# A change to a kernel

A Trainium2 kernel in raw Bass. Each change is traced through the code before it is run; then its result is given, and at the end why.

## The inputs

From the reference program:

~~~python
D_MODEL = 1024
BATCH = 1
SEQ = 256
DEPTH = 2
HEAD_DIM = 64
EPS = 1e-6
N_BRANCH = 3
CONV_WIDTH = D_MODEL
CONV_KERNEL = 31
RET_HEADS = 4
RET_QK_DIM = D_MODEL // RET_HEADS
RET_V_DIM = 2 * RET_QK_DIM
RET_CHUNK = 128
RET_THETA = 10000.0
ATTN_HEADS = D_MODEL // HEAD_DIM
ATTN_KV_HEADS = 4
ATTN_WINDOW = 128
ATTN_BLOCK = 128
ROPE_THETA = 500000.0
ROPE_DIM = HEAD_DIM // 4
IN_SPLITS = (
    2 * CONV_WIDTH,
    CONV_WIDTH,
    RET_HEADS * RET_QK_DIM,
    RET_HEADS * RET_QK_DIM,
    RET_HEADS * RET_V_DIM,
    RET_HEADS * RET_V_DIM,
    ATTN_HEADS * HEAD_DIM,
    ATTN_KV_HEADS * HEAD_DIM,
    ATTN_KV_HEADS * HEAD_DIM,
    ATTN_HEADS * HEAD_DIM,
    N_BRANCH * D_MODEL,
)
IN_WIDTH = sum(IN_SPLITS)
D_MIX = D_MODEL
N_Q_HEADS = 8
N_KV_HEADS = 2
GQA_GROUP = N_Q_HEADS // N_KV_HEADS
D_ATTN = N_Q_HEADS * HEAD_DIM
D_KV = N_KV_HEADS * HEAD_DIM
WINDOW = 128
ATT_BLOCK = 128
N_BUCKETS = 32
MAX_DISTANCE = 128
D_CONV = D_MIX // 4
CONV_WIDTH_2 = 3
def setup_inputs(seed=0):
    out = dict(first_inputs(seed))
    for name, value in second_inputs(seed + 1).items():
        if name != "x":
            out[name + "_2"] = value
    return out
def setup_inputs(seed=0):
    import zlib
    import numpy as np
    out = dict(_drawn_inputs(seed))
    spreads = {}
    factors = {'conv_b': 4.766,
     'conv_ln_g': 7.603,
     'conv_ln_b': 8.0,
     'q_norm_g': 8.0,
     'k_norm_g': 8.0,
     'attn_sink': 8.0,
     'norm1_g_2': 6.029,
     'norm2_g_2': 8.0,
     'q_norm_g_2': 8.0,
     'k_norm_g_2': 8.0,
     'attn_sink_2': 22.073,
     'sgu_b_2': 8.0,
     'out_norm_g_2': 6.944}
    for name, (base, spread) in spreads.items():
        noise = np.random.default_rng([zlib.crc32(name.encode()), seed]).standard_normal(out[name].shape)
        drawn = base * np.exp(spread * noise) if base else spread * noise
        out[name] = __import__('jax').numpy.asarray(drawn.astype(out[name].dtype))
    for name, factor in factors.items():
        out[name] = (out[name] * factor).astype(out[name].dtype)
    return out
~~~

## The kernel

This version passes the check below. Parts that the changes do not touch are left out, as marked.

~~~python
import numpy as np
from contextlib import ExitStack
import concourse.bass as bass
from concourse import mybir
F32 = mybir.dt.float32
F32R = mybir.dt.float32r
U32 = mybir.dt.uint32
ACT = mybir.ActivationFunctionType
ALU = mybir.AluOpType
AX = mybir.AxisListType
P = 128
DEPTH = 2
D = 1024
KT = D // P
T = 256
# ... lines 16 to 31 left out
def plan_first():
    pl, src = Plan(), []
    def half_units(w, c0):
        for h in (0, 1):
            src.append((w, h * 512, c0, "A"))
    def wide(name, c0, j, w="w_in", row=0):
        src.append((w, row, c0 + 256 * j, "B"))
        pl.add(name, "B", j, 1, 1)
    def half(name, w, c0, j):
        half_units(w, c0 + CH * j)
        pl.add(name, "A", j, 2, 2)
# ... lines 43 to 130 left out
class Steps:
# ... lines 132 to 137 left out
    def wait(self, n=None):
        self.engine.wait_ge(self.sem, self.n if n is None else n)
# ... lines 140 to 142 left out
def arena(nc, base, tag=""):
    at = [base]
    def place(name, shape, dtype=F32, offset=None):
# ... lines 146 to 148 left out
        if offset is None:
# ... lines 150 to 177 left out
def first_layer(nc, env, l, inp):
# ... lines 179 to 185 left out
    pb = arena(nc, env["base"], tag)
    n0, n1 = COFF["cosr"][0], COFF["iota"][0]
    CO, PA = env["const1"], env["par1"]
    pb.at[0] = env["base1"]
# ... lines 190 to 202 left out
    pb = arena(nc, env["ring_end"], tag)
# ... lines 204 to 233 left out
    with ExitStack() as cx:
        psA = cx.enter_context(nc.psum_tensor("f_psA" + tag, [P, 4, CH], F32))
        psS = cx.enter_context(nc.psum_tensor("f_psS" + tag, [P, 4, CH], F32))
        names = """diag_ready acc_read small_ready small_read
# ... lines 238 to 240 left out
            decay_exp dec_arg dec_ready ro_ready r_var r_rstd r_og x_done in_crow in_ada ada_done""".split()
        S = {n: cx.enter_context(nc.semaphore("f_" + n + tag)) for n in names}
# ... lines 243 to 263 left out
        with nc.Block() as block:
            @block.sync
            def _(sp):
                for u in range(NRAW, U1 + NRAW):
                    if u == ADA_FROM - 4:
                        sp.wait_ge(G["c_out"], 16)
                        sp.dma_start(c_row[:, :], inp["c_row"]).then_inc(S["in_crow"], 16)
                    a = ada_tile(u + 1)
                    if a is not None:
# ... lines 273 to 276 left out
                        else:
                            sp.wait_ge(S["ada_done"], a - 1)
                        sp.dma_start(ada[a % 2], inp["ada"][l * HALF_MOD + a, :, :]).then_inc(S["in_ada"], 16)
                    if u == U1:
                        sp.wait_ge(S["ada_done"], HALF_MOD)
# ... lines 282 to 290 left out
                if l == 0:
                    sp.wait_ge(S["x_done"], 4)
                    sp.dma_start(x_dram, Xr[:, :, :]).then_inc(G["x_out"], 16)
            @block.tensor
            def _(pe):
# ... lines 296 to 319 left out
                for s in steps:
# ... lines 321 to 323 left out
                    if kind == "B":
# ... lines 325 to 345 left out
                    elif kind == "A":
# ... lines 347 to 465 left out
            def _(act):
                converted = env["heads"]
                def heads(upto):
                    while converted[0] <= g0 + min(upto, U1 + 1):
# ... lines 470 to 473 left out
                        nc.scalar.activation(w_hi[:, g % NW, :], raw[:, g % NRAW, :], ACT.Copy).then_inc(G["hi_ready"], 1)
# ... lines 475 to 480 left out
                def cast_heads(first, dst, banks):
                    for b in range(banks):
                        act.wait_ge(S["small_ready"], first + b + 1)
                        nc.scalar.activation(dst[:, 2 * b:2 * b + 2, :], psS[:, (first + b) % 4, :].rearrange("p (a n) -> p a n", a=2),
                                             ACT.Copy, scale=0.5).then_inc(S["act_hi"], 1)
                heads(0)
                act.wait_ge(G["in_pa"], 16 * (l + 1))
                for kt in range(KT):
                    act.wait_ge(S["small_ready"], small["norm"] + kt // 2 + 1)
                    nc.scalar.activation(h_hi[:, kt, :], psS[:, (small["norm"] + kt // 2) % 4, (kt % 2) * T:(kt % 2 + 1) * T],
                                         ACT.Copy, scale=par["norm_g"][:, kt:kt + 1]).then_inc(S["h_hi_ready"], 1)
                nc.scalar.activation(par["decay"], par["decay"], ACT.Exp).then_inc(S["decay_exp"], 1)
                asq = 0
                for s in steps:
# ... lines 495 to 521 left out
                    elif name == "out0":
                        act.wait_ge(S["m_sum"], j + 1)
                        act.wait_ge(G["unit_done"], done("g0", 3))
                        nc.scalar.activation(h_hi[:, 2 * j:2 * j + 2, :], mf[:, 2 * j:2 * j + 2, :], ACT.Copy, scale=0.5).then_inc(S["m_hi"], 1)
                    elif name == "final":
                        for t in range(NT):
                            act.wait_ge(S["x_done"], 2 * j + t + 1)
# ... lines 529 to 538 left out
                    elif name == "conv_gate":
                        act.wait_ge(S["conv_p"], 1)
                        act.wait_ge(G["unit_done"], done("out1b", 1))
                        nc.scalar.activation(a_hi[:, :, :], cy[:, :, :], ACT.Copy, scale=0.25).then_inc(S["act_hi"], 1)
                    elif name in ("tq", "tk"):
                        m = small[f"tq{j}" if name == "tq" else "tk"]
                        dst = qT if name == "tq" else kT
                        for b in range(2):
# ... lines 547 to 549 left out
                            nc.scalar.activation(dst[:, k:k + 2, :].rearrange("p a n -> p (a n)"), psS[:, (m + b) % 4, :], ACT.Copy).then_inc(S["small_read"], 1)
                    elif name == "rv":
                        act.wait_ge(G["unit_done"], g0 + s["u"] + s["nu"])
                        for t in range(NT):
                            act.wait_ge(S["acc_read"], n + t)
                            nc.scalar.activation(rv[:, j % 2, t, :], psA[:, (n + t) % 4, :], ACT.Copy).then_inc(S["acc_read"], 1)
# ... lines 556 to 569 left out
                    elif name == "attn_probs":
# ... lines 571 to 575 left out
                        for hh in range(2):
                            nc.scalar.activation(pt[:, hh, :], psS[:, 2 + hh, :], ACT.Copy).then_inc(S["pt_read"], 1)
# ... lines 578 to 612 left out
            def _(dve):
# ... lines 614 to 616 left out
                def modulation(u):
                    a = ada_tile(u)
                    if a is not None:
                        if a == 0:
                            dve.wait_ge(S["in_crow"], 16)
                        dve.wait_ge(S["in_ada"], 16 * (a + 1))
                        V.scalar_tensor_tensor(ada[a % 2], ada[a % 2], 1.0, c_row[:, :], ALU.mult, ALU.mult, accum_out=mod[:, l * HALF_MOD + a:l * HALF_MOD + a + 1]).then_inc(S["ada_done"], 1)
# ... lines 624 to 694 left out
                for s in steps:
# ... lines 696 to 702 left out
                    A = [psA[:, (n + t) % 4, :] for t in range(NT)]
                    if name == "glu_a":
                        dve.wait_ge(S["tanh_ready"], tanh_at[n - 1] + 1)
                        for f in range(2):
                            V.scalar_tensor_tensor(vpad[:, 2 * j + f, PADC:PADC + T], tmp[:, tanh_at[n - 1] % 4, f * T:(f + 1) * T], 1.0,
                                                   A[0][:, f * T:(f + 1) * T], ALU.add, ALU.mult).then_inc(S["acc_read"], 1)
                    elif name == "cgate":
                        dve.wait_ge(S["tanh_ready"], tanh_at[n] + 1)
                        V.scalar_tensor_tensor(cg[:, 2 * j:2 * j + 2, :].rearrange("p a n -> p (a n)"), tmp[:, tanh_at[n] % 4, :], 1.0,
                                               A[0], ALU.add, ALU.mult).then_inc(S["acc_read"], 1)
                    elif name in ("agate", "rgate"):
                        for t in range(NT):
# ... lines 715 to 717 left out
                            V.scalar_tensor_tensor(dst, tmp[:, q % 4, :], 1.0, A[t],
                                                   ALU.add, ALU.mult).then_inc(S["acc_read"], 1)
                    elif name in ("aq", "akv"):
# ... lines 721 to 727 left out
                        for t in range(NT):
# ... lines 729 to 732 left out
                            else:
                                kx = kd[:, t, :].rearrange("p (h c n) -> p h c n", c=2, n=64)
                                x = kx[:, :, 0, :]
                                own.step(V.tensor_copy(av[:, t, :], A[t][:, 256:512]))
                            dve.wait_ge(S["a_rstd"], i + 1)
                            r = ARS[:, 8 * i:8 * i + nh].rearrange("p (h n) -> p h n", n=1).to_broadcast([P, nh, 64])
                            V.tensor_tensor(x, A[t][:, 0:nh * 64].rearrange("p (h n) -> p h n", n=64), r, ALU.mult).then_inc(S["acc_read"], 1)
# ... lines 740 to 747 left out
                    elif name in ("rq", "rk"):
# ... lines 749 to 751 left out
                        x = A[0].rearrange("p (a n) -> p a n", a=2)
# ... lines 753 to 758 left out
                    elif name in ("out0", "out1a", "out1b", "out2"):
# ... lines 760 to 765 left out
                        if name == "out2":
                            V.scalar_tensor_tensor(m, g, 1.0, A[0], ALU.add, ALU.mult).then_inc(S["acc_read"], 1)
                        else:
                            w = part[:, j % 2, :]
                            V.scalar_tensor_tensor(w, g, 1.0, A[0], ALU.add, ALU.mult).then_inc(S["acc_read"], 1)
# ... lines 771 to 876 left out
                    elif name == "final":
                        dve.wait_ge(G["in_x"], 16 * (l + 2))
                        for t in range(NT):
                            x = Xr[:, t, j * CH:(j + 1) * CH]
                            V.tensor_tensor(x, A[t], x, ALU.add).then_inc(S["x_done"], 1)
                    if s["nu"] and u_tap0 <= s["u"] < u_tap1:
                        known = 2 * TAPS * (j + 1 if name == "glu_a" else j if name == "glu_b" else 4)
                        taps(min(known, int(taps_total * sum(tap_share[:s["u"] + s["nu"] - u_tap0]) / sum(tap_share))))
# ... lines 885 to 895 left out
def persistent(nc, env, cx, inp):
    pb = arena(nc, (nc.sbuf_base + 31) // 32 * 32)
# ... lines 898 to 923 left out
    names = "raw0 raw1 raw2 raw3 hi_ready lo_ready unit_done in_x x_out x_sq x_eps x_sum x_rstd in_id in_co in_pa c_out bias_out".split()
# ... lines 925 to 944 left out
NE = 128
BIAS_N = 384
def plan_second():
    pl, src = Plan(), []
    def half_units(w, c0):
        for h in (0, 1):
            src.append((w, h * 512, c0, "A"))
    def narrow(name, c0, kind):
        src.append(("w_in_2", 0, c0, "B"))
        pl.add(name, kind, 0, 1, 1)
    def out_unit(name, c, *slots):
        src.append(("w_out_2", 512 if name == "outb" else 0, CH * c, "A"))
        pl.add(name, "H", c, 1, *slots)
    half_units("w_in_2", 0)
    pl.add("q", "A", 0, 2, 2)
    half_units("w_in_2", 512)
    pl.add("kvsu", "A", 0, 2, 2)
# ... lines 962 to 964 left out
    narrow("ch", 1280, "B")
    pl.add("scores", "T", 0)
    narrow("cc", 1536, "B")
    pl.add("scores", "T", 1)
    pl.add("probs", "T", 0)
    narrow("cb", 1792, "B")
# ... lines 971 to 1001 left out
MODS = 48
def prepare(nc, env, inp):
    G, Xr, xss = env["G"], env["X"], env["xss"]
    CO, PA = env["const1"], env["par1"]
    pb = arena(nc, env["base1"])
# ... lines 1007 to 1016 left out
    with ExitStack() as cx:
        psb = cx.enter_context(nc.psum_tensor("p_psb", [P, CH], F32))
        names = "in_c in_rel c_tanh_ready c_sum c_ready neg_row half_set bias_mm bias_rows".split()
        S = {n: cx.enter_context(nc.semaphore("p_" + n)) for n in names}
# ... lines 1021 to 1069 left out
def second_mixer(nc, env, l, inp):
# ... lines 1071 to 1079 left out
    pb = arena(nc, env["base"], tag)
# ... lines 1081 to 1087 left out
    pb = arena(nc, env["peer_at"], tag)
# ... lines 1089 to 1101 left out
    pb = arena(nc, env["par2_at"] + 896, tag)
# ... lines 1103 to 1118 left out
    with ExitStack() as cx:
        psA = cx.enter_context(nc.psum_tensor("s_psA" + str(l), [P, 4, CH], F32))
        psS = cx.enter_context(nc.psum_tensor("s_psS" + str(l), [P, 4, CH], F32))
        names = """in_caus in_bias g1_ready g1_read diag_ready acc_read small_ready small_read
# ... lines 1123 to 1125 left out
            x_done""".split()
        S = {n: cx.enter_context(nc.semaphore("s_" + n + str(l))) for n in names}
# ... lines 1128 to 1134 left out
        with nc.Block() as block:
            @block.sync
            def _(sp):
# ... lines 1138 to 1149 left out
                sp.wait_ge(S["x_done"], 4)
                sp.dma_start(x_dram, Xr[:, :, :]).then_inc(G["x_out"], 16)
            @block.tensor
            def _(pe):
# ... lines 1154 to 1173 left out
                for s in steps:
# ... lines 1175 to 1177 left out
                    if kind in "BC":
# ... lines 1179 to 1181 left out
                        for f in range(2):
                            for kt in range(KT):
                                c = kt * 256
                                if kind == "B":
# ... lines 1186 to 1192 left out
                    elif kind == "A":
# ... lines 1194 to 1290 left out
            def _(act):
                converted = env["heads"]
                def heads(upto):
                    while converted[0] <= g0 + min(upto, U2 - 1):
# ... lines 1295 to 1297 left out
                        nc.scalar.activation(w_hi[:, g % NW, :], raw[:, g % NRAW, :], ACT.Copy).then_inc(G["hi_ready"], 1)
# ... lines 1299 to 1305 left out
                for name, j in ACT2:
# ... lines 1307 to 1319 left out
                    elif name == "g1":
                        for b in range(2):
                            act.wait_ge(S["g1_ready"], b + 1)
                            nc.scalar.activation(g1[:, b * CH:(b + 1) * CH], psS[:, 2 + b, :], ACT.Copy).then_inc(S["g1_read"], 1)
# ... lines 1324 to 1335 left out
                    elif name == "probs":
# ... lines 1337 to 1339 left out
                        for hh in range(2):
                            nc.scalar.activation(pt[:, hh, :], psS[:, 2 + hh, 0:384], ACT.Copy).then_inc(S["pt_read"], 1)
# ... lines 1342 to 1351 left out
                    elif name == "conv_hi":
                        act.wait_ge(S["c_n"], 1)
                        for k in range(2):
                            nc.scalar.activation(a_hi[:, 4 + k, :], cy[:, k, :], ACT.Copy, scale=par["gain"][:, 4 + k:5 + k]).then_inc(S["a_hi_ready"], 1)
# ... lines 1356 to 1359 left out
                    elif name == "sgu_t":
                        act.wait_ge(S["small_ready"], small["ts"] + 1)
                        for kk in range(2):
                            nc.scalar.activation(a_hi[:, 6 + kk, :], psS[:, small["ts"] % 4, kk * T:(kk + 1) * T], ACT.Copy,
                                                 scale=par["gain"][:, 6 + kk:7 + kk]).then_inc(S["a_hi_ready"], 1)
                    elif name == "attn_t":
                        for i in range(2):
                            act.wait_ge(S["small_ready"], small["ta"] + i + 1)
                            for kk in range(2):
                                kt = 2 * i + kk
                                nc.scalar.activation(a_hi[:, kt, :], psS[:, (small["ta"] + i) % 4, kk * T:(kk + 1) * T], ACT.Copy,
                                                     scale=par["gain"][:, kt:kt + 1]).then_inc(S["a_hi_ready"], 1)
                    elif name == "out":
                        if j == 1:
                            for i in range(RING):
                                act.wait_ge(Q["raw" + str(i)], 16)
                                nc.scalar.activation(q_hi[:, i, :], q_raw[:, i, :], ACT.Copy).then_inc(Q["hi_ready"], 1)
                        for t in range(NT):
                            act.wait_ge(S["x_done"], 2 * j + t + 1)
# ... lines 1379 to 1412 left out
            def _(dve):
# ... lines 1414 to 1448 left out
                for name, j in DVE2:
# ... lines 1450 to 1459 left out
                    A = [psA[:, ((n_out[j] if name == "out" else n) + t) % 4, :] for t in range(NT)]
                    if name in ("q", "kvsu"):
# ... lines 1462 to 1468 left out
                        for t in range(NT):
# ... lines 1470 to 1473 left out
                            else:
                                kx = kd[:, t, :].rearrange("p (h c n) -> p h c n", c=2, n=64)
                                x = kx[:, :, 0, :]
                                own.step(V.tensor_copy(av[:, t, :], A[t][:, P:2 * P]))
                                own.step(V.tensor_copy(su[:, t, :], A[t][:, 256:512]))
                            dve.wait_ge(S["a_rstd"], i + 1)
                            r = ARS[:, at[i]:at[i] + nh].rearrange("p (h n) -> p h n", n=1).to_broadcast([P, nh, 64])
                            V.tensor_tensor(x, A[t][:, 0:nh * 64].rearrange("p (h n) -> p h n", n=64), r, ALU.mult).then_inc(S["acc_read"], 1)
# ... lines 1482 to 1488 left out
                    elif name == "sv":
                        x = A[0].rearrange("p (g n) -> p g n", n=64)
# ... lines 1491 to 1495 left out
                    elif name == "ch":
                        V.tensor_copy(ch[:, :, :].rearrange("p a n -> p (a n)"), A[0]).then_inc(S["acc_read"], 1)
# ... lines 1498 to 1500 left out
                    elif name == "cc":
                        dve.wait_ge(S["const_ready"], 2)
                        V.tensor_tensor(zp[:, :, 2:T + 2], A[0].rearrange("p (a n) -> p a n", a=2), ch[:, :, :], ALU.mult).then_inc(S["acc_read"], 1)
# ... lines 1504 to 1517 left out
                    elif name == "cb":
                        y = cy[:, :, :].rearrange("p a n -> p (a n)")
                        V.tensor_tensor(y, A[0], y, ALU.mult).then_inc(S["acc_read"], 1)
# ... lines 1521 to 1582 left out
                        dve.wait_ge(S["y_rstd"], 2)
                        for t in range(NT):
                            V.tensor_scalar(ya[:, t, :], ya[:, t, :], YRS[:, t:t + 1], None, ALU.mult).then_inc(S["y_n"], 1)
                    elif name == "attn_t":
                        for i in range(2):
                            dve.wait_ge(S["a_hi_ready"], 6 + 2 * i)
                            for kk in range(2):
                                kt = 2 * i + kk
                                ins = V.scalar_tensor_tensor(a_lo[:, kt, :], psS[:, (small["ta"] + i) % 4, kk * T:(kk + 1) * T], par["gain"][:, kt:kt + 1],
                                                             a_hi[:, kt, :].bitcast(F32), ALU.mult, ALU.subtract)
                                ins.then_inc(S["small_read"], 1) if kk else own.step(ins)
                    elif name == "out":
                        for t in range(NT):
                            c = slice(j * CH, (j + 1) * CH)
                            w = tmp[:, 2 * j + t, :]
                            V.tensor_tensor(w, A[t], g1[:, c], ALU.mult).then_inc(S["acc_read"], 1)
                            dve.wait_ge(S["acc_read"], n_out[j] + t + 1)
                            V.tensor_tensor(Xr[:, t, c], Xr[:, t, c], w, ALU.add).then_inc(S["x_done"], 1)
        env["rests"][0] = g0 + U2
        clear(nc, S)
# ... lines 1603 to 1623 stand in the diff
    norm_no = env["norm_no"] = env["norm_no"] + 1
    tag = str(l)
    more = l < DEPTH - 1
    Xr, ident, xss, RS, mod, GS2 = env["X"], env["ident"], env["xss"], env["rstd"], env["mods"][l], env["gain2"]
    SH2 = mod[:, 24:32]
# ... lines 1629 to 1635 stand in the diff
    hot_at = pb.at[0]
    hot1 = pb("e_hot1", [P, HOTS, GROUP, NE])
    hot2 = pb("e_hot2", [P, HOTS, GROUP, NE])
    assert pb.at[0] == env["peer_at"]
    raw, hi, lo = env["peer_ring"]
    A_at = pb.at[0] = env["ring_at"]
    A = pb("e_a", [P, NE, T])
    assert pb.at[0] <= nc.sbuf_usable_end, (pb.at[0], nc.sbuf_usable_end)
    diag = pb("e_diag", [P, NT, P], offset=hot_at)
    hv = pb("e_hv", [P, KT, T], offset=A_at)
    after = arena(nc, B_at + NT * D * 4, tag)
    c_row = after("e_crow", [P, D])
    ada = [after("e_ada0", [P, D]), after("e_ada1", [P, D])]
    gact = after("e_gact", [P, 2, T])
    g_hi = after("e_ghi", [P, 2, T], F32R)
    g_lo = after("e_glo", [P, 2, T], F32R)
    assert after.at[0] <= env["peer_at"]
    used = arena(nc, env["par2_at"] + 896, tag)
    prod = used("e_prod", [P, NT, D])
    gate = used("e_gate", [P, D])
    sq = used("e_sq", [P, 4, CH])
    FREE = -(-(used.at[0] - A_at) // (T * 4))
    late = arena(nc, A_at + FIRST * T * 4, str(l))
    keys = late("e_keys", [P, 16, NE])
    qp = late("e_qp", [P, 2, 2, T])
    sc = late("e_sc", [P, 8, 4, NE])
    sc2 = late("e_sc2", [P, 4, NE])
    tv = late("e_tv", [P, 2, NT, 8, 16])
    ti = late("e_ti", [P, 2, NT, 8, 16], U32)
    tf = late("e_tf", [P, 2, NT, 8, 16])
    cand = late("e_cand", [P, NT, 256])
    cand2 = late("e_cand2", [P, NT, 256])
    bv = late("e_bv", [P, NT, 8, 16])
    bp = late("e_bp", [P, NT, 8, 16], U32)
    bx = late("e_bx", [P, 2, NT, 8, 16], U32)
    bf = late("e_bf", [P, 2, NT, 8, 16])
    hots = late("e_hots", [P, 4, 16, 16])
    iv = late("e_iv", [P, 3, NT, P])
    esum = late("e_esum", [P, 16])
    assert late.at[0] <= A_at + NE * T * 4
    with ExitStack() as cx:
# ... lines 1677 to 1688 stand in the diff
                engine.wait_ge(Q["lo_first"], i + 1)
            elif i < BY_POOL:
                engine.wait_ge(S["lo_pool"], i + 1 - RING)
            else:
                engine.wait_ge(S["lo_dve"], i + 1 - BY_POOL)
        with nc.Block() as block:
            @block.sync
            def _(sp):
                n1 = COFF["iota"][0]
                def load(i):
                    if i < ND:
                        src = inp["down"][l * ND + i, :, :]
                    else:
                        src = inp["up"][l * NE + (i - ND), :, :]
                    lo_wait(sp, i - RING)
                    sp.dma_start(raw[:, i % RING, :], src).then_inc(raw_in[i % RING], 16)
                sp.dma_start(keys[:, :, :].rearrange("p g t -> p (g t)"), inp["keys"][l, :, :]).then_inc(S["in_keys"], 16)
# ... lines 1706 to 1712 stand in the diff
                        sp.dma_start(Xr[:, :, :], x_dram).then_inc(G["in_x"], 16)
                    a = next_mod(i) if more else None
                    if a is not None:
                        if a >= 2:
                            sp.wait_ge(S["ada_done"], a - 1)
                        sp.dma_start(ada[a % 2][:, :], inp["ada"][MODS + a, :, :]).then_inc(S["in_ada"], 16)
                    load(i)
                    if more and i in NEXT_LOADS:
                        k = NEXT_LOADS.index(i)
                        if k == 0:
                            sp.wait_ge(S["g_lo_ready"], FREE)
                            sp.dma_start(env["par2"], inp["par2"][l + 1, :, :]).then_inc(G["in_pa"], 16)
                        env["load"](sp, DEPTH * U1 + U2 + k)
                if not more:
                    for n in range(4):
                        c, t = divmod(n, 2)
                        sp.wait_ge(S["x_done"], n + 1)
                        sp.dma_start(x_dram[:, t, c * CH:(c + 1) * CH], Xr[:, t, c * CH:(c + 1) * CH]).then_inc(S["out_x"], 16)
                    sp.wait_ge(S["out_x"], 64)
# ... lines 1732 to 1741 left out
            def _(pe):
                def down(n):
                    lo_wait(pe, n)
                    if n >= 4:
                        pe.wait_ge(S["psd_read"], n - 3)
                    r = n % RING
                    for kt in range(KT):
                        c = slice(kt * P, (kt + 1) * P)
                        if n == 0:
                            pe.wait_ge(S["h_lo_ready"], kt + 1)
                        for i, (w, h) in enumerate(fp32_pieces(hi[:, r, c], lo[:, r, c], h_hi[:, kt, :], h_lo[:, kt, :])):
                            last = nc.tensor.matmul(psD(n), w, h, start=kt == 0 and i == 0, stop=kt == KT - 1 and i == 2)
                    last.then_inc(S["unit_done"], 1)
                def scores(h):
                    pe.wait_ge(S["psd_read"], 2 * h + 2)
                    if h >= 2:
                        pe.wait_ge(S["sc_copied"], h - 1)
                    for t in range(NT):
                        for k in range(2):
                            last = nc.tensor.matmul(psS(h)[:, (2 * t + k) * NE:(2 * t + k + 1) * NE], qp[:, h % 2, k, t * P:(t + 1) * P],
                                                    keys[:, 2 * h + k, :], start=True, stop=True)
                    last.then_inc(S["score_mm"], 1)
                def gates(g):
                    pe.wait_ge(S["hot1_ready"], g + 1)
# ... lines 1766 to 1772 stand in the diff
                    last.then_inc(S["w_mm"], 1)
                def up(x):
                    lo_wait(pe, ND + x)
                    pe.wait_ge(S["g_lo_ready"], x + 1)
                    b, r = x % 2, (ND + x) % RING
                    for t in range(NT):
                        tok = slice(t * P, (t + 1) * P)
                        for i, g, w in ((0, g_hi, hi), (1, g_hi, lo), (2, g_lo, hi)):
                            for c in range(2):
                                last = nc.tensor.matmul(psY(t, c), g[:, b, tok], w[:, r, c * CH:(c + 1) * CH],
                                                        start=x == 0 and i == 0, stop=x == NE - 1 and i == 2)
                    last.then_inc(S["unit_done"], 1)
                pe.wait_ge(S["diag_ready"], NT)
                for b in range(4):
                    for kk in range(2):
                        for t in range(NT):
                            c = 2 * b + kk
                            last = nc.tensor.matmul(ps[:, 4 + b, kk * T + t * P:kk * T + (t + 1) * P], Xr[:, t, c * P:(c + 1) * P], diag[:, t, :],
                                                    start=True, stop=True)
# ... lines 1792 to 1798 left out
                    scores(h - 1)
                down(PQ)
                scores(7)
                for n in range(PQ + 1, PQ + FIRST):
                    down(n)
                pe.wait_ge(S["sc_copied"], 8)
                pe.wait_ge(S["iv_ready"], 1)
                for i in range(3):
                    for t in range(NT):
                        last = nc.tensor.transpose(ps[:, 4 + i, t * P:(t + 1) * P], iv[:, i, t, :], ident[:, :])
                    last.then_inc(S["picks_mm"], 1)
                for g in range(GROUPS):
                    gates(g)
                    n = staged_after(g)
                    if n is not None:
                        down(n)
                for n in range(PQ + FIRST + STAGED, ND):
                    down(n)
                pe.wait_ge(S["psd_read"], ND)
                for c in range(KT):
# ... lines 1819 to 1825 stand in the diff
            def _(act):
                def head(i):
                    act.wait_ge(raw_in[i % RING], 16 * (i // RING + 1))
                    if i >= RING:
                        act.wait_ge(S["unit_done"], i - RING + 1)
                    nc.scalar.activation(hi[:, i % RING, :], raw[:, i % RING, :], ACT.Copy).then_inc(Q["hi_ready"], 1)
                def take(n):
                    act.wait_ge(S["unit_done"], n + 1)
                    x = n - PQ
                    if x < 0:
                        h, k = divmod(n, 2)
                        if h >= 2 and k == 0:
                            act.wait_ge(S["score_mm"], h - 1)
                        ins = nc.scalar.activation(qp[:, h % 2, k, :], psD(n), ACT.Copy)
                    elif x < FIRST:
                        ins = nc.scalar.activation(A[:, x, :], psD(n), ACT.Gelu)
# ... lines 1842 to 1848 stand in the diff
                            act.wait_ge(S["weighted"], w - 1)
                        ins = nc.scalar.activation(gact[:, w % 2, :], psD(n), ACT.Gelu)
                    ins.then_inc(S["psd_read"], 1)
                def scores_out(h):
                    act.wait_ge(S["score_mm"], h + 1)
                    nc.scalar.activation(sc[:, h, :, :].rearrange("p a n -> p (a n)"), psS(h), ACT.Copy).then_inc(S["sc_copied"], 1)
                def gated_last(g):
                    k = GROUP - 1
                    t = g * GROUP + k
                    if g >= HOTS:
                        act.wait_ge(S["w_mm"], g - HOTS + 1)
                    row = hot1[:, g % HOTS, k, :]
# ... lines 1861 to 1876 stand in the diff
                for kt in range(KT):
                    act.wait_ge(S["norm_mm"], kt // 2 + 1)
                    nc.scalar.activation(hv[:, kt, :], ps[:, 4 + kt // 2, (kt % 2) * T:(kt % 2 + 1) * T], ACT.Identity,
                                         scale=GS2[:, kt:kt + 1], bias=SH2[:, kt:kt + 1]).then_inc(S["hv_ready"], 1)
                for n in range(PQ + FIRST):
                    if n == PQ + FIRST - 4:
                        act.wait_ge(S["t_sub"], 1)
                        nc.scalar.activation(iv[:, 2, :, :], iv[:, 2, :, :], ACT.Exp).then_inc(S["t_exp"], 1)
                    take(n)
                    if 3 <= n <= PQ and (n % 2 or n == PQ):
                        scores_out(n // 2 - 1)
                    head(n + RING)
                act.wait_ge(S["picks_copied"], 3)
                nc.scalar.activation(ngT[:, :], gT[:, :].rearrange("p (g k) -> p g k", k=GROUP)[:, :, GROUP - 1], ACT.Copy, scale=-1.0).then_inc(S["neg_ready"], 1)
                act.wait_ge(S["neg_ready"], 1)
                gated_last(0)
                gated_last(1)
# ... lines 1894 to 1900 stand in the diff
                        head(n + RING)
                n = staged_after(GROUPS - 1)
                take(n)
                head(n + RING)
                for n in range(PQ + FIRST + STAGED, ND):
                    take(n)
                    head(n + RING)
                    if n == ND - 2:
                        weighted_head(0)
                weighted_head(1)
                for x in range(NE):
                    if x + 2 < NE:
                        weighted_head(x + 2)
                    if x + RING < NE:
                        head(ND + x + RING)
                    if more and x in (NE - 10, NE - 8):
                        g = env["heads"][0]
                        act.wait_ge(env["raw_in"][g % env["NRAW"]], 16 * (g // env["NRAW"] + 1))
                        nc.scalar.activation(env["w_hi"][:, g % env["NW"], :], env["raw"][:, g % env["NRAW"], :], ACT.Copy).then_inc(G["hi_ready"], 1)
                        env["heads"][0] += 1
                    if x == FREE + 4:
                        act.wait_ge(S["gate_mm"], 1)
                        act.wait_ge(S["g_lo_ready"], FREE)
                        nc.scalar.activation(gate[:, :].rearrange("p (a n) -> p a n", a=2), ps[:, 0:2, :], ACT.Copy).then_inc(S["gate_ready"], 1)
                if more:
                    for n in range(4):
                        c, t = divmod(n, 2)
                        act.wait_ge(S["x_done"], n + 1)
# ... lines 1929 to 1931 left out
            def _(dve):
# ... lines 1933 to 1971 left out
                    own.step(V.tensor_scalar(bx[:, 0, :, h, :], bp[:, :, h, :], 4, None, ALU.logical_shift_right))
                    own.step(V.tensor_scalar(bx[:, 1, :, h, :], bp[:, :, h, :], 15, None, ALU.bitwise_and))
                    own.step(V.tensor_copy(kt4(tf[:, :, :, h, :]), kt4(ti[:, :, :, h, :])))
                    own.wait(own.n - 1)
                    own.link(V.tensor_copy(kt4(bf[:, :, :, h, :]), kt4(bx[:, :, :, h, :])))
                    which = kt4(bf[:, :, :, h, :]).rearrange("p q (s c) -> p q s c", c=1).to_broadcast([P, 4, 16, 16])
                    places = iota[:, 0:16].rearrange("p (q s c) -> p q s c", q=1, s=1).to_broadcast([P, 4, 16, 16])
                    own.link(V.tensor_tensor(hots[:, :, :, :], which, places, ALU.is_equal))
                    num = kt4(tf[:, :, :, h, :]).rearrange("p q (s c) -> p q s c", s=1).to_broadcast([P, 4, 16, 16])
                    own.link(V.tensor_tensor(hots[:, :, :, :], hots[:, :, :, :], num, ALU.mult))
                    own.step(V.tensor_reduce(iv[:, 0:2, :, h * 16:(h + 1) * 16].rearrange("p k t s -> p (k t) s"), hots[:, :, :, :], AX.X, ALU.add))
                def gated(g):
                    if g >= HOTS:
                        dve.wait_ge(S["w_mm"], g - HOTS + 1)
                    for k in range(GROUP - 1):
                        t = g * GROUP + k
                        ins = V.tensor_scalar(hot1[:, g % HOTS, k, :], iota[:, :], i1T[:, t:t + 1], gT[:, t:t + 1], ALU.is_equal, ALU.mult)
                    ins.then_inc(S["hot1_ready"], 1)
                    tokens = slice(g * GROUP, (g + 1) * GROUP)
# ... lines 1991 to 2000 stand in the diff
                        V.tensor_tensor(lo[:, i % RING, :], raw[:, i % RING, :], hi[:, i % RING, :].bitcast(F32), ALU.subtract).then_inc(S["lo_dve"], 1)
                def modulation(i):
                    a = next_mod(i) if more else None
                    if a is not None:
                        if a == 0:
                            dve.wait_ge(S["in_crow"], 16)
                        dve.wait_ge(S["in_ada"], 16 * (a + 1))
                        V.scalar_tensor_tensor(ada[a % 2][:, :], ada[a % 2][:, :], 1.0, c_row[:, :], ALU.mult, ALU.mult,
                                               accum_out=env["mods"][l + 1][:, a:a + 1]).then_inc(S["ada_done"], 1)
                def weigh(n):
                    x = n - PQ
                    dve.wait_ge(S["psd_read"], n + 1)
                    V.tensor_tensor(A[:, x, :], A[:, x, :], gact[:, (x - FIRST - STAGED) % 2, :], ALU.mult).then_inc(S["weighted"], 1)
                def weighted_rest(x):
                    dve.wait_ge(S["g_hi_ready"], x + 1)
                    V.tensor_tensor(g_lo[:, x % 2, :], A[:, x, :], g_hi[:, x % 2, :].bitcast(F32), ALU.subtract).then_inc(S["g_lo_ready"], 1)
                dve.wait_ge(G["x_rstd"], norm_no)
                for t in range(NT):
                    V.tensor_scalar(diag[:, t, :], ident[:, :], RS[:, t:t + 1], None, ALU.mult).then_inc(S["diag_ready"], 1)
                for kt in range(KT):
                    dve.wait_ge(S["hv_ready"], kt + 1)
                    own.link(V.tensor_copy(h_hi[:, kt, :], hv[:, kt, :]))
                    V.tensor_tensor(h_lo[:, kt, :], hv[:, kt, :], h_hi[:, kt, :].bitcast(F32), ALU.subtract).then_inc(S["h_lo_ready"], 1)
                dve.wait_ge(S["in_const"], 16)
                for h in range(8):
                    choose(h)
                    key_numbers(h)
                own.wait()
                best = bv[:, :, :, :].rearrange("p t h s -> p (t h) s")
                e = iv[:, 2, :, :].rearrange("p t (h s) -> p (t h) s", s=16)
                V.tensor_tensor(e, best, best[:, :, 0:1].to_broadcast([P, 16, 16]), ALU.subtract).then_inc(S["t_sub"], 1)
                dve.wait_ge(S["t_exp"], 1)
                own.link(V.tensor_reduce(esum[:, :], e, AX.X, ALU.add))
                own.link(V.reciprocal(esum[:, :], esum[:, :]))
                V.tensor_tensor(e, e, esum[:, :].rearrange("p (a c) -> p a c", c=1).to_broadcast([P, 16, 16]), ALU.mult).then_inc(S["iv_ready"], 1)
                for i, dst in enumerate((i1T, i2T, gT)):
                    dve.wait_ge(S["picks_mm"], i + 1)
                    V.tensor_copy(dst[:, :], ps[:, 4 + i, 0:T]).then_inc(S["picks_copied"], 1)
                dve.wait_ge(S["picks_copied"], 3)
# ... lines 2040 to 2061 stand in the diff
                    modulation(n + 3)
                    if n == ND - 1:
                        weighted_rest(0)
                weighted_rest(1)
                for x in range(NE):
                    if x + 2 < NE:
                        weighted_rest(x + 2)
                    rest(ND + x + RING)
                    modulation(ND + x + 3)
                if more:
                    for _ in range(2):
                        g = env["rests"][0]
                        dve.wait_ge(G["hi_ready"], g + 1)
                        V.tensor_tensor(env["w_lo"][:, g % env["NRAW"], :], env["raw"][:, g % env["NRAW"], :],
                                        env["w_hi"][:, g % env["NW"], :].bitcast(F32), ALU.subtract).then_inc(G["lo_ready"], 1)
                        env["rests"][0] += 1
                dve.wait_ge(S["gate_ready"], 1)
                dve.wait_ge(S["unit_done"], NU)
                dve.wait_ge(G["in_x"], 16 * (DEPTH + 2 + l))
                for n in range(5):
                    if n < 4:
                        c, t = divmod(n, 2)
                        cols = slice(c * CH, (c + 1) * CH)
                        V.tensor_tensor(prod[:, t, cols], psY(t, c), gate[:, cols], ALU.mult).then_inc(S["prod_done"], 1)
                    if n:
                        c, t = divmod(n - 1, 2)
                        cols = slice(c * CH, (c + 1) * CH)
                        dve.wait_ge(S["prod_done"], n)
                        V.tensor_tensor(Xr[:, t, cols], Xr[:, t, cols], prod[:, t, cols], ALU.add).then_inc(S["x_done"], 1)
        clear_sems(nc, Q)
        clear(nc, S)
def program(nc, inp):
    env = dict(xd=inp["out"], bias_rows=inp["bias_rows"])
    with ExitStack() as cx:
# ... lines 2096 to 2099 left out
        for l in range(DEPTH):
            with ExitStack() as layer:
                names = "raw0 raw1 raw2 hi_ready lo_first".split()
# ... lines 2103 to 2106 left out
def unit_array(w, r0, c0, layout):
    tiles, cols = (4, 512) if layout == "A" else (8, 256)
# ... lines 2109 to 2148 left out
def second_arrays(c_2, rel_bias_2, w_ada_2, b_ada_2, norm1_g_2, norm2_g_2, w_in_2, q_norm_g_2, k_norm_g_2, attn_sink_2,
# ... lines 2150 to 2154 left out
    ada = np.empty((DEPTH * MODS, P, D), f)
    par = np.empty((DEPTH, P, P2N), f)
    for l in range(DEPTH):
        for u, (w, r0, c0, layout) in enumerate(SRC2):
            ws2[l * U2 + u] = unit_array(weights[w][l], r0, c0, layout)
        ada[l * MODS:(l + 1) * MODS] = w_ada_2[l].T.reshape(MODS, P, D)
# ... lines 2161 to 2174 left out
    return dict(c=np.tile(c_2[0], (P, 1)),
                rel=rel_bias_2, pick=pick, ada=ada, par2=par,
                sgw=np.ascontiguousarray(sgu_w_2.transpose(0, 3, 1, 2).reshape(DEPTH, P, 4 * P)),
                keys=np.ascontiguousarray(peer_sub_keys_2.transpose(0, 4, 1, 2, 3).reshape(DEPTH, P, 16 * NE)),
                down=np.concatenate([peer_wq_2.reshape(DEPTH, KT, P, PQ, P).transpose(0, 3, 2, 1, 4).reshape(DEPTH, PQ, P, D),
                                     peer_down_2.reshape(DEPTH, NE, NE, KT, P).transpose(0, 1, 4, 3, 2).reshape(DEPTH, NE, P, D)],
                                    axis=1).reshape(DEPTH * ND, P, D),
                up=peer_up_2.reshape(DEPTH * NE, NE, D)), ws2
# ... lines 2183 to 2204 left out
~~~

## The check

Each version is built for the chip and then run in the instruction-level simulator with its race detector on. The run must end, and the outputs must be finite and agree with the reference within bounds. A version can fail by a data race, a semaphore race, a deadlock, NaN or inf, wrong values, a read of memory that it has not written, or a refusal by the build. The simulator fills memory that was never written with NaN and refuses most reads of bytes that still belong to an earlier tile.

## Change 1, to the kernel above

~~~diff
--- before.py
+++ after.py
@@ -1603,21 +1603,29 @@
 PQ = 16
 ND = PQ + NE
 NU = ND + NE
-FIRST = 56
-STAGED = 11
+FIRST = 38
+STAGED = 40
 GROUP = 4
 GROUPS = T // GROUP
+PAIRS = GROUPS // 2
 HOTS = 3
 RING = 3
 BY_POOL = PQ + FIRST + RING
+SIDES = 11
 def staged_after(g):
     n = (g + 1) * STAGED // GROUPS
     return PQ + FIRST + n - 1 if n > g * STAGED // GROUPS else None
+STAGED_IN = [g for g in range(GROUPS) if staged_after(g) is not None]
+CUT_PAIR = [min(PAIRS, (g + 4) // 2) for g in STAGED_IN]
+CUT = [2 * GROUP * p for p in CUT_PAIR]
+def rows_in_a(p):
+    return FIRST + sum(c <= p for c in CUT_PAIR)
 ADA_UNIT = PQ + FIRST + STAGED + 8
+ADA_SPAN = NU - 5 - ADA_UNIT
 def next_mod(i):
     k = i - ADA_UNIT
-    a = k * MODS // 176
-    return a if 0 <= a < MODS and (k == 0 or (k - 1) * MODS // 176 < a) else None
+    a = k * MODS // ADA_SPAN
+    return a if 0 <= a < MODS and (k == 0 or (k - 1) * MODS // ADA_SPAN < a) else None
 NEXT_LOADS = [ND + 84 + 9 * k for k in range(4)]
 def peer(nc, env, l, inp):
     x_dram, G, Q = env["xd"], env["G"], env["Q"]
@@ -1629,7 +1637,7 @@
     h_hi, h_lo = env["h_hi"], env["h_lo"]
     pb = arena(nc, env["X_at"], tag)
     B_at = pb.at[0]
-    B = pb("e_b", [P, STAGED, T])
+    B = pb("e_b", [P, SIDES, T])
     i1T, i2T, gT = (pb("e_" + n, [P, T]) for n in ("i1T", "i2T", "gT"))
     ngT = pb("e_ngT", [P, GROUPS])
     iota = pb("e_iota", [P, P])
@@ -1677,12 +1685,12 @@
         ps = cx.enter_context(nc.psum_tensor("e_ps" + str(l), [P, 8, CH], F32))
         names = """in_const in_keys diag_ready hv_ready h_lo_ready norm_mm lo_pool lo_dve unit_done psd_read score_mm sc_copied
             dve_step t_sub t_exp iv_ready picks_mm picks_copied hot1_ready hot2_ready hot1_act dist_ready neg_ready w_mm w_read_dve w_read_act
-            staged_mult weighted g_hi_ready g_lo_ready gate_mm gate_ready prod_done x_done out_x in_crow in_ada ada_done""".split()
+            staged_mult b_part weighted g_hi_ready g_lo_ready gate_mm gate_ready prod_done x_done out_x in_crow in_ada ada_done""".split()
         S = {n: cx.enter_context(nc.semaphore("e_" + n + str(l))) for n in names}
         raw_in = [Q["raw0"], Q["raw1"], Q["raw2"]]
         psD = lambda n: ps[:, n % 4, 0:T]
         psS = lambda i: ps[:, 4 + i % 2, :]
-        psW = lambda g: ps[:, 4 + g % 4, :].rearrange("p (k n) -> p n k", k=GROUP)
+        psW = lambda p: ps[:, 4 + 2 * (p % 2):6 + 2 * (p % 2), :].rearrange("p b (k n) -> p n (b k)", k=GROUP)
         psY = lambda t, c: ps[:, 4 + 2 * t + c, :]
         def lo_wait(engine, i):
             if i < RING:
@@ -1706,7 +1714,7 @@
                 sp.dma_start(iota[:, :], inp["consts"][:, n1:n1 + P]).then_inc(S["in_const"], 16)
                 for i in range(RING, NU):
                     if i == ADA_UNIT:
-                        sp.wait_ge(S["staged_mult"], 1)
+                        sp.wait_ge(S["staged_mult"], STAGED)
                         if more:
                             sp.dma_start(c_row[:, :], inp["c_row"]).then_inc(S["in_crow"], 16)
                     if i == ADA_UNIT + 4:
@@ -1766,7 +1774,7 @@
                     pe.wait_ge(S["hot2_ready"], g + 1)
                     pe.wait_ge(S["hot1_act"], g + 1)
                     if g >= 4:
-                        pe.wait_ge(S["w_read_act"], g - 3)
+                        pe.wait_ge(S["w_read_act"], (g - 4) // 2 + 1)
                     for k in range(GROUP):
                         last = nc.tensor.matmul(ps[:, 4 + g % 4, k * NE:(k + 1) * NE], hot2[:, g % HOTS, k, :], hot1[:, g % HOTS, k, :],
                                                 start=True, stop=True)
@@ -1819,7 +1827,7 @@
                     last = nc.tensor.matmul(ps[:, c // 4, (c % 4) * P:(c % 4 + 1) * P], mod[:, 40 + c:41 + c].to_broadcast([P, P]), ident[:, :],
                                             start=True, stop=True)
                 last.then_inc(S["gate_mm"], 1)
-                pe.wait_ge(S["w_read_act"], GROUPS)
+                pe.wait_ge(S["w_read_act"], PAIRS)
                 for x in range(NE):
                     up(x)
             @block.scalar
@@ -1842,7 +1850,13 @@
                     elif x < FIRST + STAGED:
                         if x == FIRST:
                             act.wait_ge(G["x_out"], 16 * (l + 2))
-                        ins = nc.scalar.activation(B[:, x - FIRST, :], psD(n), ACT.Gelu)
+                        k = x - FIRST
+                        if k >= SIDES:
+                            act.wait_ge(S["staged_mult"], k - SIDES + 1)
+                        ins = nc.scalar.activation(B[:, k % SIDES, 0:CUT[k]], psD(n)[:, 0:CUT[k]], ACT.Gelu)
+                        if CUT[k] < T:
+                            ins.then_inc(S["b_part"], 1)
+                            ins = nc.scalar.activation(A[:, x, CUT[k]:T], psD(n)[:, CUT[k]:T], ACT.Gelu)
                     else:
                         w = x - FIRST - STAGED
                         if w >= 2:
@@ -1861,16 +1875,17 @@
                     nc.scalar.activation(row, iota[:, :], ACT.Abs, bias=i1T[:, t:t + 1], scale=-1.0).then_inc(S["dist_ready"], 1)
                     act.wait_ge(S["dist_ready"], g + 1)
                     nc.scalar.activation(row, row, ACT.Relu, bias=gT[:, t:t + 1], scale=ngT[:, g:g + 1]).then_inc(S["hot1_act"], 1)
-                def to_a(g):
-                    act.wait_ge(S["w_read_dve"], g + 1)
-                    nc.scalar.activation(A[:, FIRST:NE, g * GROUP:(g + 1) * GROUP], psW(g)[:, FIRST:NE, :], ACT.Copy).then_inc(S["w_read_act"], 1)
+                def to_a(p):
+                    act.wait_ge(S["w_read_dve"], p + 1)
+                    n = rows_in_a(p)
+                    nc.scalar.activation(A[:, n:NE, p * 2 * GROUP:(p + 1) * 2 * GROUP], psW(p)[:, n:NE, :], ACT.Copy).then_inc(S["w_read_act"], 1)
                 def weighted_head(x):
                     if x >= 2:
                         act.wait_ge(S["unit_done"], ND + x - 1)
                     if x < FIRST:
-                        act.wait_ge(S["w_read_dve"], GROUPS)
+                        act.wait_ge(S["w_read_dve"], PAIRS)
                     elif x < FIRST + STAGED:
-                        act.wait_ge(S["staged_mult"], 1)
+                        act.wait_ge(S["staged_mult"], x - FIRST + 1)
                     else:
                         act.wait_ge(S["weighted"], x - FIRST - STAGED + 1)
                     nc.scalar.activation(g_hi[:, x % 2, :], A[:, x, :], ACT.Copy).then_inc(S["g_hi_ready"], 1)
@@ -1894,7 +1909,8 @@
                 for g in range(GROUPS):
                     if g + 2 < GROUPS:
                         gated_last(g + 2)
-                    to_a(g)
+                    if g % 2:
+                        to_a(g // 2)
                     n = staged_after(g - 1) if g else None
                     if n is not None:
                         take(n)
@@ -1991,10 +2007,19 @@
                     V.tensor_tensor(hot2[:, g % HOTS, :, :], iota[:, :].rearrange("p (a n) -> p a n", a=1).to_broadcast([P, GROUP, NE]),
                                     i2T[:, tokens].rearrange("p (a n) -> p a n", n=1).to_broadcast([P, GROUP, NE]),
                                     ALU.is_equal).then_inc(S["hot2_ready"], 1)
-                def into_a(g):
-                    dve.wait_ge(S["w_mm"], g + 1)
-                    a = A[:, 0:FIRST, g * GROUP:(g + 1) * GROUP]
-                    V.tensor_tensor(a, psW(g)[:, 0:FIRST, :], a, ALU.mult).then_inc(S["w_read_dve"], 1)
+                def into_a(p):
+                    dve.wait_ge(S["w_mm"], 2 * p + 2)
+                    n = rows_in_a(p)
+                    dve.wait_ge(S["psd_read"], PQ + n)
+                    a = A[:, 0:n, p * 2 * GROUP:(p + 1) * 2 * GROUP]
+                    V.tensor_tensor(a, psW(p)[:, 0:n, :], a, ALU.mult).then_inc(S["w_read_dve"], 1)
+                def staged(p):
+                    for k in range(STAGED):
+                        if CUT_PAIR[k] == p:
+                            dve.wait_ge(S["w_read_act"], p)
+                            dve.wait_ge(S["psd_read"], PQ + FIRST + k + 1)
+                            a = A[:, FIRST + k, 0:CUT[k]]
+                            V.tensor_tensor(a, a, B[:, k % SIDES, 0:CUT[k]], ALU.mult).then_inc(S["staged_mult"], 1)
                 def rest(i):
                     if BY_POOL <= i < NU:
                         dve.wait_ge(Q["hi_ready"], i + 1)
@@ -2040,22 +2065,21 @@
                 dve.wait_ge(S["psd_read"], PQ + FIRST)
                 for g in range(GROUPS):
                     gated(g)
-                    if g >= 2:
-                        into_a(g - 2)
-                    n = staged_after(g - 4) if g >= 4 else None
+                    if g >= 3 and g % 2:
+                        into_a((g - 3) // 2)
+                        staged((g - 3) // 2)
+                    n = staged_after(g - 3) if g >= 3 else None
                     if n is not None:
                         rest(n + RING)
-                into_a(GROUPS - 2)
-                into_a(GROUPS - 1)
-                for g in range(GROUPS - 4, GROUPS):
+                into_a(PAIRS - 1)
+                for g in range(GROUPS - 3, GROUPS):
                     n = staged_after(g)
                     if n is not None:
                         rest(n + RING)
-                dve.wait_ge(S["w_read_act"], GROUPS)
                 first = PQ + FIRST + STAGED
                 dve.wait_ge(S["psd_read"], first)
-                a = A[:, FIRST:FIRST + STAGED, :]
-                V.tensor_tensor(a, a, B[:, :, :], ALU.mult).then_inc(S["staged_mult"], 1)
+                staged(PAIRS - 1)
+                staged(PAIRS)
                 for n in range(first, ND):
                     weigh(n)
                     rest(n + RING)
~~~

### Trace

1. Hunks in order.
- Constants: FIRST 56→38, STAGED 11→40, new PAIRS=32, SIDES=11, `STAGED_IN`, `CUT_PAIR`, `CUT`, `rows_in_a`; the `next_mod` span becomes ADA_SPAN.
- `B` is [P, SIDES, T].
- New semaphore `b_part`; `psW` covers two banks.
- SP waits for `staged_mult` STAGED.
- `gates` waits for a pair count, `up` for PAIRS.
- `take` splits its gelu between B and A.
- `to_a` and `weighted_head` go by pair or row.
- The ACT loop calls `to_a` on odd g.
- `into_a` goes by pair; `staged` is new.
- The DVE loop and tail are reordered; one wait is removed.

2. Constants. `staged_after(g)` first fires for k at g=ceil(1.6(k+1))-1: k=0→1, 1→3, 2→4, 3→6, 4→7, 11→19, 35→57, 36→59, 37→60, 38→62, 39→63. That makes 40 values. CUT_PAIR: 2, 3, 4, 5, 5, ..., k=35→30, k=36→31, k=37..39→32. CUT: 16, 24, 32, ..., 248, 256, 256, 256. The list never decreases, so `rows_in_a(p)` is a prefix: p=0→38, p=2→39, p=31→75.

3. Space. B still has 11 rows of 1024 bytes, so everything after it keeps its address. `late` starts at row 38 instead of 56, leaving more room under its assert. Keys now take rows 38..45 of A. ACT writes A rows ≥38 only after `act.wait_ge(S["picks_copied"], 3)`, which follows the transposes of iv and, on DVE, every `choose`. What earlier layers keep at those bytes is in lines left out; the DMA into keys opens this block as it did before.

4. `psW(p)`: slice [P,2,512] as `"p b (k n) -> p n (b k)"`. The b step is 512 and the k step 128 with count 4, so b and k merge to step 128, count 8. Tokens come out as 8p+4b+k; g=2p+b stands in bank 4+g%4, the same bank. The Trainium skill's advanced-details page says one instruction may read several PSUM banks. `into_a` has one PSUM input and one SBUF input, which is legal.

5. Does every (row, token) get exactly one product? Row 38+k, pair p below CUT_PAIR: `to_a` copies W into A because 38+k ≥ rows_in_a(p), and `staged` multiplies by B. Pair p at or above: gelu is in `A[:, x, CUT[k]:T]` and `into_a(p)` multiplies by W. For k=0: columns 0:16 by `staged(2)`, 16:256 by `into_a(2..31)`. For k=39: all 256 by `staged(32)`, no A half. Rows 78.. go through `to_a` and `weigh`. Coverage is exact, with no unwritten byte read.

6. PSUM banks 4..7. `gates(4)` and `gates(5)` wait for `w_read_act` (g-4)//2+1=1, so `to_a(0)` is done, and that waited for `w_read_dve` 1. `gates(63)` waits for 30, pair 29, the last user of bank 7. While `to_a(p)` reads one pair of banks, `into_a(p+1)` reads the other. `up` waits for 32, after both readers of all pairs. No two engines meet in a bank.

7. Can ACT's gelu into A miss `into_a`? `dve.wait_ge(S["psd_read"], PQ + n)` demands the take of row n-1. For p=2, n=39, value 55: take(54). For p=31, n=75, value 91: take(90). Each row's `psd_read` is on its second activation, so the wait covers it.

8. Does `psd_read` also cover the first activation, whose `b_part` nobody awaits? `staged` reads B after `psd_read` PQ+FIRST+k+1, raised by the later instruction. The Trainium skill's TensorE page calls ACT strict FIFO, and the PSUM page says engine-attached updates fire on completion. `gated` already signals three `tensor_scalar` writes by the last alone, though on DVE. A detector crediting only the signalling instruction would object here; the printed lines point the other way.

9. B slot reuse. k=11 goes to slot 0 and waits for `staged_mult` 1, which is k=0, done by `staged(2)` in DVE trip 7; the take is in ACT trip 20. k=39 waits for 29, k=28, with CUT_PAIR 25, in DVE trip 53. Increments run in k order since CUT_PAIR never falls. Closed.

10. Do concurrent writes in A overlap? `to_a(p)` on ACT writes rows ≥rows_in_a(p) in columns 8p..8p+7. `into_a(p+1)` on DVE has other columns. Take k writes columns ≥CUT[k] of its row, while `staged(k)` has columns below. Byte sets are disjoint, although row ranges now interleave as they did not before; exact tracking sees no conflict.

11. Deadlock, by trips. ACT trip g odd runs `to_a(p)`, 2p+1=g, needing `into_a(p)` in DVE trip g+2. That needs `w_mm` g+1, so `gates(g)`, which needs `gated_last(g)` from ACT trip g-2 and DVE trip g. DVE's rest in trip g+1 is for `staged_after(g-2)`, whose head ACT issued in trip g-1. In trip g+2, `into_a` stands ahead of its rest, whose head comes after this `to_a`. So there is no cycle. The `staged(p)` wait for `w_read_act` p is `to_a(p-1)`, ACT trip 2p-1, satisfied by `into_a(p-1)` two DVE trips earlier.

12. PE `down(n_k)` needs lo(n_k), from rest in DVE trip g_{k-3}+3, at most g_k-1. That trip needs gates up to g_k-3 only. For k=39: rest(93) comes from k=36, trip 62. Closed.

13. Tail. The loop's last trip, 63, runs `into_a(30)` and `staged(30)`. Then come `into_a(31)` and rests for g=62, 63 (i=95, 96). Rest(95)'s head follows `to_a(31)`, which needed `into_a(31)`: order right. Head(96) follows take(93), which waits for 29, already met. Next `psd_read` 94, `staged(31)` for k=36, `staged(32)` for k=37..39. All 40 increments appear.

14. The removed `dve.wait_ge(S["w_read_act"], GROUPS)` protected `weigh` as well. `staged(32)` waits for `w_read_act` 32 before `weigh`, and is never empty. It is replaced.

15. SP at i=102 waits for `staged_mult` 40. Nothing before that needs load 102: heads reach 96 and rests 96 by then. Afterwards c_row (B_at+8192) overwrites B sides 8..10, and ada0/ada1 reach i2T and hot1; all their readers precede count 40, since DVE passed `into_a(31)`, so `gates(63)` is done. gact overlaps hot1/hot2, but take(94) waits for `unit_done` 95, after the gates on PE.

16. `next_mod`: span 165, a=47 at k=162, i=264, below 272. DVE calls `modulation` for i=97..274, covering 102..264. The SP wait `ada_done` a-1 refers to a trip several units earlier. All 48 columns are made.

17. `weighted_head`: row 38+k waits for `staged_mult` k+1, but its columns ≥CUT come from `into_a`. Rows 0.. on the same queue already waited for `w_read_dve` 32, so it holds. Lo numbering: BY_POOL=57 and DVE's first rest is 54+3=57, so `lo_dve` counts from 1. The Pool loop is left out.

18. Weighing. No fault follows from the printed lines. The riskiest access is `staged` reading B under a `psd_read` carried by the following activation; in-order ACT closes it, with slot reuse closed by `act.wait_ge(S["staged_mult"], k - SIDES + 1)`. The remaining doubt lies in that credit and in unseen lines. The forecast is that the version passes.

Verdict before the run: it passes the check (chance of passing: 83 in 100).

### Result

The version passed the check.

## Why change 1 passed

A near version read memory that it had not written, or went out of bounds:

~~~text
RuntimeError: Attempt to read data for sbuf tensor k_mod1_53 (id: 10) accessed memory that's partially uninitialized
~~~

From that version to this one:

~~~diff
--- before.py
+++ after.py
@@ -1622,8 +1622,9 @@
     return FIRST + sum(c <= p for c in CUT_PAIR)
 ADA_UNIT = PQ + FIRST + STAGED + 8
+ADA_SPAN = NU - 5 - ADA_UNIT
 def next_mod(i):
     k = i - ADA_UNIT
-    a = k * MODS // 176
-    return a if 0 <= a < MODS and (k == 0 or (k - 1) * MODS // 176 < a) else None
+    a = k * MODS // ADA_SPAN
+    return a if 0 <= a < MODS and (k == 0 or (k - 1) * MODS // ADA_SPAN < a) else None
 NEXT_LOADS = [ND + 84 + 9 * k for k in range(4)]
 def peer(nc, env, l, inp):
~~~

The near version's fault lies in the schedule of the next layer's modulation loads, which it left unscaled. With FIRST=38 and STAGED=40, ADA_UNIT is 16+38+40+8 = 102, and NU is 272. MODS=48 columns must be issued by SP in `for i in range(RING, NU)` and reduced by DVE up to `modulation(ND + x + 3)`, that is i=274.

The near version kept the constant 176. There a=47 needs k=173, so i=275: SP stops at 271 (k=169, a=46) and DVE at 274 (k=172, a=46). Columns 0..46 are written and column 47 never is. Its message, a partially uninitialized `k_mod1_53`, fits that; it is likely `env["mods"][1]`, whose allocation is left out. The printed reader of column 47 is `mod[:, 40 + c:41 + c]` at c=7.

The kernel before the change also used 176, but its ADA_UNIT was 91, so a=47 came at i=264. Here `ADA_SPAN = NU - 5 - ADA_UNIT` is 165: a=47 at k=162, again i=264, and no column is skipped because 48/165 is below 1. The rule comes from the code's loop bounds and the message.

The row split also holds: `into_a` and `to_a` split the rows at the same `rows_in_a(p)`, and `CUT` is `2 * GROUP` times `CUT_PAIR`, so each row and pair gets one product.

The trace in hindsight. Step 16 decided it: "a=47 at k=162, i=264, below 272", with DVE reaching 274, is exactly the count the near version misses. Step 18 ranked another access riskiest, the `staged` read of B under the later activation's `psd_read`; the pass settles that doubt of step 8 for the race detector, though not for the chip. Steps 3 and 17 rested partly on left-out lines (earlier layers' bytes, the Pool loop) and said so.

To carry over. When a change moves the start of a schedule that spreads a fixed number of loads over loop trips, compute the trip of the last item and compare it with the final trip of both the issuing and the consuming loop.
